# A change to a kernel

A Trainium2 kernel in raw Bass. Each change is traced through the code before it is run; then its result is given, and at the end why.

## The inputs

From the reference program:

~~~python
D_MODEL = 2048
BATCH = 1
SEQ = 512
DEPTH = 1
S5_WIDTH = D_MODEL // 4
S5_GROUP = 16
S5_GROUPS = S5_WIDTH // S5_GROUP
S5_STATE = 64
S5_DT_MIN = 1e-3
S5_DT_MAX = 1e-1
POOL_WIDTH = D_MODEL // 4
POOL_WINDOWS = (2, 4, 8, 16)
POOL_NGROUPS = len(POOL_WINDOWS)
POOL_GROUP = POOL_WIDTH // POOL_NGROUPS
GLA_HEADS = 4
GLA_V_WIDTH = D_MODEL // 2
GLA_K_WIDTH = GLA_V_WIDTH // 2
GLA_DK = GLA_K_WIDTH // GLA_HEADS
GLA_DV = GLA_V_WIDTH // GLA_HEADS
GLA_GATE_RANK = 16
GLA_TAU = 16.0
GLA_CHUNK = 64
MIX_WIDTH = S5_WIDTH + POOL_WIDTH + GLA_V_WIDTH
IN_SPLITS = (S5_WIDTH, POOL_WIDTH, GLA_K_WIDTH, GLA_K_WIDTH, GLA_V_WIDTH, GLA_GATE_RANK, GLA_V_WIDTH)
IN_WIDTH = sum(IN_SPLITS)
D_FF = 5632
CONV_WIDTH = 3
PLE_DIM = 256
EPS = 1e-6
kernel_name = "hymba_s5_pool_gla_hybrid"
~~~

The reference program's inputs, by name, type and shape:

~~~text
x: float32 [1, 512, 2048]
p: float32 [1, 1, 512, 256]
norm_mix_w: float32 [1, 2048]
w_in: float32 [1, 2048, 4112]
s5_a_re: float32 [1, 32, 64]
s5_a_im: float32 [1, 32, 64]
s5_log_dt: float32 [1, 32]
s5_b_re: float32 [1, 32, 64, 16]
s5_b_im: float32 [1, 32, 64, 16]
s5_c_re: float32 [1, 32, 16, 64]
s5_c_im: float32 [1, 32, 16, 64]
s5_d: float32 [1, 512]
s5_w_glu: float32 [1, 512, 512]
s5_b_glu: float32 [1, 512]
pool_w: float32 [1, 4, 128, 128]
pool_scale: float32 [1, 512]
gla_w_a2: float32 [1, 16, 512]
gla_b_a: float32 [1, 512]
gla_norm_w: float32 [1, 256]
w_out: float32 [1, 2048, 2048]
norm_ffn_w: float32 [1, 2048]
w_up: float32 [1, 2048, 11264]
conv_w: float32 [1, 3, 5632]
conv_b: float32 [1, 5632]
w_down: float32 [1, 5632, 2048]
norm_ple_w: float32 [1, 2048]
w_ple: float32 [1, 256, 2048]
w_pg: float32 [1, 2048, 2048]
final_norm_w: float32 [2048]
~~~

## The kernel

This version passes the check below. Parts that the changes do not touch are left out, as marked.

~~~python
from contextlib import ExitStack, contextmanager
import math
import concourse.bass as bass
from concourse import mybir
P = 128
SEQ = 512
D = 2048
KT = D // P
D_FF = 5632
FT = D_FF // P
QUARTERS = 4
QT = FT // QUARTERS
PLE_KT = 2
# ... lines 14 to 17 left out
PAIRS = 16
STATES = 64
POOL_TILES = 4
HEADS = 4
CHUNK = 64
CHUNKS = SEQ // CHUNK
DV = 256
RANK = 16
N_U, N_Q, N_K, N_G, N_V, N_POOL, N_R = 0, 4, 8, 12, 13, 21, 25
IN_TILES = 33
OUT0 = IN_TILES
FFN0 = OUT0 + KT
UP = 2 * QT
PER_QUARTER = UP + KT
PLE0 = FFN0 + QUARTERS * PER_QUARTER
# ... lines 33 to 39 left out
for _name, _n in (("mix", KT), ("ffn", KT), ("ple", KT), ("final", KT), ("d", 4), ("b_glu", 4), ("pscale", 4),
# ... lines 41 to 60 left out
        self.sem, self.at, self.n = sem, 0, 0
# ... lines 62 to 67 left out
def repeat(eng, times, **per):
    start = {k: c.at for k, (c, _) in per.items()}
    seen = {k: c.n for k, (c, _) in per.items()}
    with eng.Fori(0, times) as i:
        for k, (c, m) in per.items():
            c.at = start[k] + i * m
        yield i
    for k, (c, m) in per.items():
        assert c.n - seen[k] == m, (k, c.n - seen[k], m)
        c.at, c.n = start[k] + times * m, seen[k] + times * m
def build(nc, A):
    with ExitStack() as ctx:
        def sb(name, shape, dt=F32, where=ctx):
            return where.enter_context(nc.sbuf_tensor(name, shape, dt))
        def sem(name):
            return ctx.enter_context(nc.semaphore(name))
        xs_hi = sb("xs_hi", [P, KT, SEQ], F32R)
        xs_lo = sb("xs_lo", [P, KT, SEQ], F32R)
        w_raw = [sb(f"w_raw{s}", [P, D]) for s in range(2)]
        w_hi = [sb(f"w_hi{s}", [P, D], F32R) for s in range(2)]
        w_lo = [sb(f"w_lo{s}", [P, D], F32R) for s in range(2)]
        Y = sb("Y", [P, KT, SEQ])
# ... lines 90 to 94 left out
        def par(name, i=0, n=1):
            if isinstance(i, int):
                return params[:, PC[name] + i:PC[name] + i + n]
            return params[:, bass.ds(i + PC[name], n)]
        mix = ExitStack()
# ... lines 100 to 107 stand in the diff
        CM = sb("CM", [P, 2, PAIRS, 32], where=s5)
        s5s = sb("s5s", [P, 17, PAIRS], where=s5)
        turns = sb("turns", [P, SEQ], where=s5)
        prod = sb("prod", [P, SEQ], where=s5)
        st_re = sb("st_re", [P, SEQ], where=s5)
        st_im = sb("st_im", [P, SEQ], where=s5)
        st_t = sb("st_t", [P, SEQ], where=s5)
        s5.close()
        gla = ExitStack()
        log_a = sb("log_a", [P, SEQ], where=gla)
        e_buf = sb("e_buf", [P, SEQ], where=gla)
        k_dec = sb("k_dec", [P, SEQ], where=gla)
        k_tok = sb("k_tok", [P, 4, P], where=gla)
        v_tok = sb("v_tok", [P, 4, DV], where=gla)
        sc = sb("sc", [P, 4, P], where=gla)
        S = sb("S", [P, CHUNKS - 1, DV], where=gla)
        decay = sb("decay", [P, CHUNKS], where=gla)
        gla.close()
        mix.close()
        outp = ExitStack()
        x_res = sb("x_res", [P, KT, SEQ], where=outp)
        outp.close()
        pg = ExitStack()
        ple = sb("ple", [P, KT, SEQ], where=pg)
# ... lines 132 to 140 left out
        conv_in = sb("conv_in", [P, SEQ + 2])
# ... lines 142 to 149 left out
        B_in = [QKV[:, 8 + c, :] for c in range(2)]
        B_bar = [QKV[:, 10 + c, :] for c in range(2)]
        B_prod = QKV[:, 12, :]
        x_sq = [QKV[:, 14 + b, :] for b in range(2)]
        x_ss = QKV[:, 7, :]
        x_var = QKV[:, 6, :]
# ... lines 156 to 159 left out
        x_diag = QKV[:, 5, :]
        bank = [ctx.enter_context(nc.psum_tensor(f"bank{b}", [P, SEQ], F32)) for b in range(8)]
        params_in = sem("params_in")
        x_in = [sem(f"x_in{g}") for g in range(4)]
        sq_used = sem("sq_used")
        s5_in = sem("s5_in")
# ... lines 166 to 172 stand in the diff
        lo_made = sem("lo_made")
        tile_done = sem("tile_done")
        evacuated = sem("evacuated")
# ... lines 176 to 233 left out
        o_norm = sem("o_norm")
        r_silu = sem("r_silu")
        y_gla_made = sem("y_gla_made")
# ... lines 237 to 259 left out
        lo_begun = sem("lo_begun")
        scaled = sem("scaled")
        copied = sem("copied")
        hi_begun = sem("hi_begun")
# ... lines 264 to 266 left out
        W_FULL, W_G, W_DOWN = D, KT * RANK, QT * P
        HALF_Q = PER_QUARTER // 2
        def landed(eng, c, e=0):
            eng.wait_ge(w_in[c % 2], (e + c // 2 + 1) * 16)
        def in_width(n):
            return W_G if n == N_G else W_FULL
        def in_bank(n):
            return n if n < 4 else n % 2
# ... lines 275 to 278 left out
        def _(sp):
            def weights(c, e, src, width, free=True):
                if free:
                    sp.wait_ge(lo_made, 2 * e + c - 1)
                sp.dma_start(w_raw[c % 2][:, 0:width], src).then_inc(w_in[c % 2], 16)
            for n in range(IN_TILES):
                src = A["w_in_g"] if n == N_G else A["w_in"][n - (n > N_G)]
                if n == 0:
                    sp.dma_start(params[:], A["params"]).then_inc(params_in, 16)
                    for g in range(4):
                        gs = slice(X_GROUPS[g], X_GROUPS[g + 1])
                        sp.dma_start(Y[:, gs, :], A["x"][:, gs, :]).then_inc(x_in[g], 16)
                        if g == 0:
                            weights(n, 0, src, D, free=False)
                else:
                    weights(n, 0, src, in_width(n), free=n >= 2)
                if n == 1:
                    sp.dma_start(ident[:], A["ident"]).then_inc(s5_in, 16)
                    sp.dma_start(iota_t[:], A["iota"]).then_inc(s5_in, 16)
                    for c in range(2):
                        sp.dma_start(B_in[c], A["s5_b"][:, c, :]).then_inc(s5_in, 16)
                    sp.dma_start(CM[:], A["s5_c"]).then_inc(s5_in, 16)
                    sp.dma_start(causal[:], A["causal"]).then_inc(a2_in, 16)
                    sp.dma_start(w_a2[:], A["w_a2"]).then_inc(a2_in, 16)
                    sp.dma_start(corr[:], A["corr"]).then_inc(a2_in, 16)
                if n == HEAD_SLOT + 2:
                    sp.wait_ge(states_made, PAIRS)
                    sp.dma_start(Y[:, 12:16, :], A["w_glu"]).then_inc(glu_in, 16)
                if n == HEAD_SLOT + 5:
                    sp.wait_ge(glu_done, 4)
                    sp.dma_start(w_pool, A["w_pool"]).then_inc(wpool_in, 16)
# ... lines 310 to 320 stand in the diff
                        weights(FFN0 + s, q * HALF_Q + i, A["w_up"][q * UP + 2 * i + s], W_FULL)
                with sp.Fori(0, KT // 2) as i:
                    for s in range(2):
                        weights(FFN0 + UP + s, q * HALF_Q + i, A["w_down"][q * KT + 2 * i + s], W_DOWN)
            sp.wait_ge(mid_lo_made, FT)
            for k in range(PLE_KT):
                sp.dma_start(p_raw[k], A["p"][:, k, :]).then_inc(p_in, 16)
            for s in range(2):
                weights(PLE0 + s, 0, A["w_ple"][s], W_FULL)
            with sp.Fori(0, KT // 2) as i:
                for s in range(2):
                    weights(PG0 + s, i, A["w_pg"][2 * i + s], W_FULL)
            for t in range(KT):
                from_pool = t % 3 == 2 and t // 3 < POOL_OUT
                j = t // 3 if from_pool else POOL_OUT + t - min((t + 1) // 3, POOL_OUT)
                sp.wait_ge(*((out_pool_made, j + 1) if from_pool else (out_made, j + 1 - POOL_OUT)))
                sp.dma_start(A["out"][:, j, :], Y[:, j, :]).then_inc(written, 16)
            sp.wait_ge(written, 16 * KT)
        @block.tensor
        def _(pe):
            def product(out, w_h, w_l, x_h, x_l, first, last):
# ... lines 342 to 352 stand in the diff
                        last.then_inc(front_read, 1)
                last.then_inc(tile_done, 1)
            def spread_sum(n_squares, src, out):
# ... lines 356 to 368 left out
            def turn_b():
                pe.wait_ge(bbar_made, 1)
                for c in range(2):
                    for j in range(S5_TILES):
                        js = slice(j * P, (j + 1) * P)
                        t = nc.tensor.transpose(bank[4 + c][:, js], B_bar[c][:, js], ident[:])
                t.then_inc(b_turned, 1)
            def bu(i):
                c, rows = i // 4, slice(32 * (i % 4), 32 * (i % 4) + 32)
# ... lines 378 to 421 left out
            def head_logits(h):
# ... lines 423 to 429 left out
                nc.tensor.matmul(bank[7][:], w_a2[:, h * P:(h + 1) * P], g_lr[:], start=True,
                                 stop=True).then_inc(logits_made, 1)
            def head_turn(h):
# ... lines 433 to 437 left out
                for e in range(2):
                    for j in range(4):
                        js = slice(j * P, (j + 1) * P)
                        m = nc.tensor.transpose(bank[3 + e][:, js], QKV[:, 8 + 2 * h + e, js], ident[:])
                m.then_inc(v_turned, 1)
                pe.wait_ge(kr_made, h + 1)
                if h >= 2:
                    pe.wait_ge(o_norm, h - 1)
                for j in range(4):
                    js = slice(j * P, (j + 1) * P)
                    m = nc.tensor.transpose(bank[2][:, js], QKV[:, 4 + h, js], ident[:])
# ... lines 449 to 453 left out
                for j in range(4):
                    ts = slice(j * P, (j + 1) * P)
                    m = nc.tensor.matmul(bank[5][:, ts], k_dec[:, ts], QKV[:, h, ts], start=True, stop=True)
                m.then_inc(scores_made, 1)
            def head_kv(h):
# ... lines 459 to 464 left out
                for c in range(CHUNKS - 1):
                    rows = slice(CHUNK * (c % 2), CHUNK * (c % 2) + CHUNK)
                    m = nc.tensor.matmul(kv_place(c), k_tok[rows, c // 2, :], v_tok[rows, c // 2, :], start=True, stop=True)
                m.then_inc(kv_made, 1)
            def head_o(h):
                pe.wait_ge(sc_masked, h + 1)
                pe.wait_ge(S_made, h + 1)
                pe.wait_ge(logits_out, min(h + 2, HEADS))
                for e in range(2):
                    es = slice(e * P, (e + 1) * P)
                    for j in range(4):
                        nc.tensor.matmul(bank[6 + e][:, j * P:(j + 1) * P], v_tok[:, j, es], sc[:, j, :],
                                         start=True, stop=False, skip_group_check=True)
                        for c in (2 * j, 2 * j + 1):
                            if c >= 1:
                                ts = slice(c * CHUNK, (c + 1) * CHUNK)
                                m = nc.tensor.matmul(bank[6 + e][:, ts], S[:, c - 1, es], QKV[:, h, ts],
                                                     start=False, stop=c % 2 == 1, skip_group_check=True)
                m.then_inc(o_made, 1)
            def head_norm(h):
                pe.wait_ge(o_squared, h + 1)
                pe.wait_ge(S_made, min(h + 2, HEADS))
                if h >= 1:
                    pe.wait_ge(o_norm, h)
# ... lines 489 to 501 stand in the diff
                        sum_tokens(KT, [x_ss], bank[7], sum_spread)
                    if n == 3 and k == 1:
                        spread(diag_made, 1, x_diag, bank[7], rstd_spread)
                    if k == KT // 2:
                        if n == HEAD_SLOT + 3:
                            glu(3)
                        if n in (HEAD_SLOT + 5, HEAD_SLOT + 7):
# ... lines 509 to 519 stand in the diff
                    read_states(n - READ_SLOT)
                if BU_SLOT <= n < BU_SLOT + PAIRS:
                    bu(n - BU_SLOT)
# ... lines 523 to 538 left out
            for n in (OUT0, OUT0 + 1):
                pe.wait_ge(lo_made, n + 1)
                pe.wait_ge(evacuated, n - 1)
                def before(k, n=n):
                    if n == OUT0:
                        pe.wait_ge(xs_lo_made, KT + k + 1)
                tile(n % 2, bank[n % 2][:], xs_hi, xs_lo, KT, before)
            with pe.Fori(1, KT // 2) as i:
                for s in range(2):
                    pe.wait_ge(lo_made, 2 * i + (OUT0 + s + 1))
                    pe.wait_ge(evacuated, 2 * i + (OUT0 + s - 1))
                    tile((OUT0 + s) % 2, bank[(OUT0 + s) % 2][:], xs_hi, xs_lo, KT, front=s == 1)
            def up_pair(q, i):
                first = isinstance(i, int)
                for s in range(2):
                    n = PER_QUARTER * q + 2 * i + (FFN0 + s)
                    pe.wait_ge(lo_made, n + 1)
                    pe.wait_ge(evacuated, n - 1)
                    def before(k, s=s):
# ... lines 558 to 561 left out
                    tile((FFN0 + s) % 2, bank[(FFN0 + s) % 2][:], xs_hi, xs_lo, KT, before)
            def down_tiles(q):
                with pe.Fori(0, KT // 2) as i:
                    for s in range(2):
                        n = PER_QUARTER * q + 2 * i + (FFN0 + UP + s)
                        pe.wait_ge(lo_made, n + 1)
                        pe.wait_ge(evacuated, n - 1)
                        def before(k, s=s):
                            if s == 0 and k in (0, QT - 1):
                                pe.wait_ge(mid_lo_made, QT * q + (QT - 1 if k == 0 else QT))
                        tile((FFN0 + UP + s) % 2, bank[(FFN0 + UP + s) % 2][:], mid_hi, mid_lo, QT, before)
            up_pair(0, 0)
            with pe.Fori(1, QT) as i:
                up_pair(0, i)
            down_tiles(0)
            with pe.Fori(1, QUARTERS) as q:
                with pe.Fori(0, QT) as i:
# ... lines 579 to 581 left out
            for s in range(2):
                pe.wait_ge(lo_made, PLE0 + s + 1)
                slot = (PLE0 + s) % 2
                for u in range(PLE_PER):
# ... lines 586 to 588 left out
                    for k in range(PLE_KT):
                        ks = slice((u * PLE_KT + k) * P, (u * PLE_KT + k + 1) * P)
                        m = product(bank[3 + j % 4][:], w_hi[slot][:, ks], w_lo[slot][:, ks], p_hi[:, k, :],
# ... lines 592 to 594 left out
            with pe.Fori(0, KT // 2) as i:
                for s in range(2):
                    pe.wait_ge(lo_made, 2 * i + (PG0 + s + 1))
                    pe.wait_ge(evacuated, 2 * i + (PG0 - 2 + s - 1))
                    before = (lambda k: pe.wait_ge(xs_lo_made, 3 * KT + k + 1)) if s == 0 else None
                    tile((PG0 + s) % 2, bank[(PG0 + s) % 2][:], xs_hi, xs_lo, KT, before)
# ... lines 601 to 604 left out
        def _(act):
            link_count = Count(a_link)
            def link(ins):
                act.wait_ge(a_link, link_count.inc(ins))
            def w_half(c, e=0, width=W_FULL, used=0):
# ... lines 610 to 615 stand in the diff
            def x_half(k, gain=None):
                scale = 1.0 if gain is None else par(gain, k)
                nc.scalar.activation(xs_hi[:, k, :], Y[:, k, :], ACT.Identity, scale=scale).then_inc(xs_hi_made, 1)
            def square(src, used, made):
# ... lines 620 to 625 left out
            def trig(i):
                act.wait_ge(turns_made, i + 1)
                if i < 2:
                    act.wait_ge(tile_done, 1)
# ... lines 630 to 650 left out
            def head_tokens(h):
                act.wait_ge(v_turned, h + 1)
                for e in range(2):
                    m = nc.scalar.activation(v_tok[:, :, e * P:(e + 1) * P],
                                             bank[3 + e][:].rearrange("p (j d) -> p j d", j=4), ACT.Copy)
                m.then_inc(v_tok_made, 1)
                act.wait_ge(k_turned, h + 1)
                nc.scalar.activation(k_tok[:], bank[2][:].rearrange("p (j d) -> p j d", j=4),
                                     ACT.Copy).then_inc(k_tok_made, 1)
            def head_out(h):
                act.wait_ge(o_made, h + 1)
                for e in range(2):
                    m = nc.scalar.activation(QKV[:, 8 + 2 * h + e, :], bank[6 + e][:], ACT.Copy)
                m.then_inc(o_out, 1)
                act.wait_ge(o_out, h + 1)
                for e in range(2):
                    m = nc.scalar.activation(QKV[:, h + 4 * e, :], QKV[:, 8 + 2 * h + e, :], ACT.Square)
# ... lines 668 to 675 left out
            def silu_r(k):
                act.wait_ge(evacuated, N_R + k + 1)
                nc.scalar.activation(Y[:, 8 + k, :], Y[:, 8 + k, :], ACT.Silu).then_inc(r_silu, 1)
            act.wait_ge(params_in, 16)
            nc.scalar.activation(s5s[:, 0, :], par("log_dt", 0, PAIRS), ACT.Exp).then_inc(dt_made, 1)
            for g in range(4):
                act.wait_ge(x_in[g], 16)
# ... lines 683 to 694 stand in the diff
                if k >= 2:
                    act.wait_ge(sq_used, k - 1)
                nc.scalar.activation(x_sq[k % 2], Y[:, k, :], ACT.Square).then_inc(squared, 1)
                if k == KT // 2 - 1:
                    w_half(2)
# ... lines 700 to 702 left out
            w_half(3)
            root(0, norm4[:, 1, :], norm4[:, 0, :])
            act.wait_ge(rstd_spread, 1)
            nc.scalar.activation(rstd[:], bank[7][:], ACT.Copy).then_inc(rstd_made, 1)
            for n in range(2, IN_TILES):
                s = n - HEAD_SLOT
                if s == 3:
                    gate_glu(3)
                if s in (5, 7, 9, 10):
# ... lines 712 to 719 stand in the diff
                        nc.scalar.activation(BT[c][:], bank[4 + c][:].rearrange("p (j d) -> p j d", j=4),
                                             ACT.Copy).then_inc(bt_made, 1)
                if BU_SLOT - 1 <= n < BU_SLOT - 1 + PAIRS:
# ... lines 723 to 738 left out
                    silu_r(s - 4)
            silu_r(6)
            act.wait_ge(front_read, 1)
# ... lines 742 to 749 stand in the diff
                elif k < 8:
                    act.wait_ge(y_pool_made, 4)
                else:
                    act.wait_ge(y_gla_made, k - 7)
                x_half(k)
            with act.Fori(0, KT // 2 - 1) as i:
                for s in range(2):
                    w_half(OUT0 + 2 + s, i)
                    square(Y[:, bass.ds(2 * i + s, 1), :], 2 * i + (KT + s), 2 * i + (OUT0 + s + 1))
            w_half(FFN0)
            square(Y[:, KT - 2, :], 2 * KT - 2, FFN0 - 1)
            act.wait_ge(front_read, KT // 2)
            for k in range(KT):
                if k == KT // 2:
                    act.wait_ge(tile_done, FFN0)
                x_half(k, "ffn")
                if k == KT // 2:
                    square(Y[:, KT - 1, :], 2 * KT - 1, FFN0)
                if k == KT - 4:
                    w_half(FFN0 + 1)
            root(1, rstd[:], val[:])
            def up_pair(q, i, width):
                e = q * HALF_Q + i
                f = q * QT + i
                w_half(FFN0 + 2, e, width)
# ... lines 775 to 777 left out
                dst = mid_hi[:, i, :] if isinstance(i, int) else mid_hi[:, bass.ds(i, 1), :]
                nc.scalar.activation(dst, val[:], ACT.Copy).then_inc(mid_hi_made, 1)
                w_half(FFN0 + 3, e, width)
            def quarter(q, last):
                with act.Fori(0, QT - 1) as i:
                    up_pair(q, i, W_FULL)
                up_pair(q, QT - 1, W_DOWN)
                with act.Fori(0, KT // 2 - 1) as i:
                    for s in range(2):
                        w_half(FFN0 + UP + 2 + s, q * HALF_Q + i, W_DOWN)
                        square(Y[:, bass.ds(2 * i + s, 1), :], KT * q + 2 * i + (2 * KT + s),
                               PER_QUARTER * q + 2 * i + (FFN0 + UP + s + 1))
                if last:
                    act.wait_ge(p_in, 16 * PLE_KT)
                    for k in range(PLE_KT):
                        nc.scalar.activation(p_hi[:, k, :], p_raw[k], ACT.Copy).then_inc(p_hi_made, 1)
                for s in range(2):
                    w_half(FFN0 + PER_QUARTER + s, q * HALF_Q)
                    square(Y[:, KT - 2 + s, :], KT * q + (3 * KT - 2 + s), PER_QUARTER * q + (FFN0 + PER_QUARTER - 1 + s))
            with act.Fori(0, QUARTERS - 1) as q:
                quarter(q, False)
            quarter(QUARTERS - 1, True)
            for k in range(KT):
                x_half(k, "ple")
                if k == 10:
                    landed(act, PG0)
                    act.wait_ge(ple_done, PLE_PER)
                    nc.scalar.activation(w_hi[PG0 % 2][:], w_raw[PG0 % 2][:], ACT.Copy).then_inc(hi_made, 1)
                act.wait_ge(ple_done, k + 1)
                nc.scalar.activation(ple[:, k, :], bank[3 + k % 4][:], ACT.Copy).then_inc(ple_out, 1)
            w_first(PG0 + 1)
            root(2, rstd[:], val[:])
            def gate(i, s, last):
                j = 2 * i + s
                if not last:
                    w_half(PG0 + 2 + s, i, used=2)
# ... lines 814 to 817 left out
                src = Y[:, j, :] if isinstance(i, int) else Y[:, bass.ds(j, 1), :]
                nc.scalar.activation(sq[:], src, ACT.Square).then_inc(squared, 1)
            with act.Fori(0, KT // 2 - 1) as i:
# ... lines 821 to 828 left out
            nc.scalar.activation(rstd[:], bank[2][:], ACT.Copy).then_inc(copied, 1)
        @block.vector
        def _(dve):
            tt, ts, stt = nc.vector.tensor_tensor, nc.vector.tensor_scalar, nc.vector.scalar_tensor_tensor
            links = Count(v_link)
            def link(ins):
                dve.wait_ge(v_link, links.inc(ins))
            def w_rest(c, e=0, width=W_FULL):
# ... lines 837 to 842 stand in the diff
                if gain is None:
                    ins = tt(xs_lo[:, k, :], Y[:, k, :], hi, ALU.subtract)
                else:
                    ins = stt(xs_lo[:, k, :], Y[:, k, :], par(gain, k), hi, ALU.mult, ALU.subtract)
                ins.then_inc(xs_lo_made, 1)
# ... lines 848 to 857 left out
            def rms(n, spread, v):
                dve.wait_ge(sum_spread, n + 1)
                ts(v, spread[:], 1.0 / D, EPS, ALU.mult, ALU.add).then_inc(var_made, 1)
# ... lines 861 to 863 left out
            def rms_small(src, scale, made, root, diag, n, dst, between=None):
# ... lines 865 to 868 left out
                dve.wait_ge(root, n)
                link(newton(y, v, t))
                tt(dst.rearrange("p (j t) -> p j t", t=P), ident[:].unsqueeze(1).to_broadcast([P, 4, P]),
# ... lines 872 to 878 stand in the diff
                    dst = QKV[:, n - N_Q, :]
                elif n == N_G:
                    dst = g_lr[:]
                elif n < N_POOL:
                    dst = QKV[:, 8 + n - N_V, :]
                elif n < N_R:
# ... lines 885 to 891 left out
                tt(dst, bank[in_bank(n)][0:m, :], rstd[0:m, :], ALU.mult).then_inc(evacuated, 1)
            def find_turns(i):
# ... lines 894 to 899 left out
                link(ts(turns[:], turns[:], TO_INT, None, ALU.subtract))
                link(stt(turns[:], iota_t[:], col[1], turns[:], ALU.mult, ALU.subtract))
                link(stt(turns[:], iota_t[:], col[2], turns[:], ALU.mult, ALU.add))
                ts(turns[:], turns[:], 0.5, -0.5, ALU.min, ALU.max).then_inc(turns_made, 1)
            def rotate_scan(i):
# ... lines 905 to 918 left out
                link(tt(im, im, prod[:], ALU.subtract))
# ... lines 920 to 924 left out
            def head_gate(h):
# ... lines 926 to 928 left out
                link(stt(log_a[:], log_a[:], 0.0, e_buf[:], ALU.min, ALU.subtract))
                for c in range(CHUNKS):
                    ts_ = slice(c * CHUNK, (c + 1) * CHUNK)
# ... lines 932 to 935 left out
                last = log_a[:, CHUNK - 1:SEQ:CHUNK].unsqueeze(2).to_broadcast([P, CHUNKS, CHUNK])
                tt(chunks(k_tail), last, chunks(log_a[:]), ALU.subtract).then_inc(diff_made, 1)
            def head_scale(h):
                q, k = QKV[:, h, :], QKV[:, 4 + h, :]
# ... lines 940 to 963 left out
            def head_rms(h):
                dve.wait_ge(o_summed, h + 1)
                rms_small(bank[2], 1.0 / DV, o_var, o_root, o_diag, h + 1, QKV[:, h, :])
                if h == HEADS - 1:
                    for k in range(KT // 4):
                        x_rest(k, 1)
                dve.wait_ge(o_spread, h + 1)
                for e in range(2):
                    o = QKV[:, 8 + 2 * h + e, :]
                    m = stt(o, o, par("gla_w", e), bank[2][:], ALU.mult, ALU.mult)
                m.then_inc(o_norm, 1)
                dve.wait_ge(o_norm, h + 1)
            def gate_r(k):
                dve.wait_ge(r_silu, k + 1)
                tt(Y[:, 8 + k, :], Y[:, 8 + k, :], QKV[:, 8 + k, :], ALU.mult).then_inc(y_gla_made, 1)
# ... lines 979 to 983 left out
            a_re, a_im, inverse, square = par("a_re", 0, PAIRS), par("a_im", 0, PAIRS), s5s[:, 13, :], s5s[:, 16, :]
            dve.wait_ge(params_in, 16)
            link(tt(inverse, a_re, a_re, ALU.mult))
            link(tt(square, a_im, a_im, ALU.mult))
            link(tt(inverse, inverse, square, ALU.add))
            nc.vector.reciprocal(inverse, inverse).then_inc(inverse_made, 1)
            for g in range(4):
# ... lines 991 to 1002 stand in the diff
                dve.wait_ge(sq_used, k + 1)
                if k == KT // 2 - 1:
                    w_rest(2)
            dve.wait_ge(s5_in, 80)
            dve.wait_ge(sum_spread, 1)
            rms_small(bank[7], 1.0 / D, var_made, root_made, diag_made, 1, x_diag, between=lambda: w_rest(3))
# ... lines 1009 to 1011 left out
            for n in range(2, IN_TILES):
                s = n - HEAD_SLOT
                if s == 3:
                    dve.wait_ge(glu_sig, 4)
# ... lines 1016 to 1028 stand in the diff
                if s in (4, 6):
                    scale_pool(s - 4)
                if s == 0:
                    dve.wait_ge(y_added, 4)
                    nc.vector.memset(sc[:], 0.0).then_inc(sc_zeroed, 1)
# ... lines 1034 to 1041 stand in the diff
                    rotate_scan(n - BU_SLOT)
                if READ_SLOT + 3 <= n < READ_SLOT + PAIRS and (n - READ_SLOT) % 4 == 3:
                    add_skip((n - READ_SLOT) // 4)
                if s in (0, 2, 4, 6):
                    head_scale(s // 2)
                if s in (1, 3, 5, 7):
                    head_mask((s - 1) // 2)
# ... lines 1049 to 1063 stand in the diff
                tt(row(Y), row(x_res), out, ALU.add).then_inc(evacuated, 1)
                if follow is not None:
# ... lines 1066 to 1073 stand in the diff
            add_x(KT // 2 - 1, 0, (FFN0,))
            for k in range(KT // 2):
                x_rest(k, 2, "ffn")
            add_x(KT // 2 - 1, 1, None, square=False)
            for k in range(KT // 2, KT):
                x_rest(k, 2, "ffn")
# ... lines 1080 to 1098 stand in the diff
                dve.wait_ge(evacuated, n + (FFN0 + 2))
                dve.wait_ge(silu_made, f + 1)
                tt(val[:], val[:], silu_g[:], ALU.mult).then_inc(mid_made, 1)
                dve.wait_ge(mid_hi_made, f + 1)
                if isinstance(i, int):
                    hi, lo, v = mid_hi[:, i, :], mid_lo[:, i, :], val[:]
                else:
                    hi, lo = mid_hi[:, bass.ds(i, 1), :], mid_lo[:, bass.ds(i, 1), :]
                    v = val[:].unsqueeze(1)
                tt(lo, v, hi.bitcast(F32), ALU.subtract).then_inc(mid_lo_made, 1)
                dve.wait_ge(mid_lo_made, f + 1)
                w_rest(FFN0 + 3, e, width)
            def add_down(q, i, s, follow, width):
                j = 2 * i + s
                n = PER_QUARTER * q + j
                dve.wait_ge(tile_done, n + (FFN0 + UP + 1))
                out = bank[(FFN0 + UP + s) % 2][:]
                if isinstance(i, int):
                    y = Y[:, j, :]
                else:
                    y, out = Y[:, bass.ds(j, 1), :], out.unsqueeze(1)
                tt(y, y, out, ALU.add).then_inc(evacuated, 1)
                w_rest(follow, q * HALF_Q + (i if width == W_DOWN else 0), width)
                add_square(KT * q + j + 2 * KT)
            def quarter(q, last):
                with repeat(dve, QT - 1, links=(links, 2)) as i:
# ... lines 1125 to 1127 left out
                with repeat(dve, KT // 2 - 1, links=(links, 0)) as i:
                    for s in range(2):
                        add_down(q, i, s, FFN0 + UP + 2 + s, W_DOWN)
                if last:
                    for k in range(PLE_KT):
                        dve.wait_ge(p_hi_made, k + 1)
                        tt(p_lo[:, k, :], p_raw[k], p_hi[:, k, :].bitcast(F32), ALU.subtract).then_inc(p_lo_made, 1)
                for s in range(2):
                    add_down(q, KT // 2 - 1, s, FFN0 + PER_QUARTER + s, W_FULL)
            with repeat(dve, QUARTERS - 1, links=(links, 2 * QT + 1)) as q:
                quarter(q, False)
            quarter(QUARTERS - 1, True)
            for k in range(KT):
                x_rest(k, 3, "ple")
                if k == 10:
                    w_rest(PG0)
            w_rest(PG0 + 1)
            rms(2, bank[2], val[:])
            link(nc.vector.memset(ss[:], 0.0))
            def add_gated(i, s, follow, square=True):
                j = 2 * i + s
                dve.wait_ge(tile_done, j + (PG0 - 2 + 1))
                tt(conv_acc[:], bank[(PG0 + s) % 2][:], rstd[:], ALU.mult).then_inc(evacuated, 1)
                if follow is not None:
                    w_rest(*follow)
                if isinstance(i, int):
                    y, g, v, gate = Y[:, j, :], ple[:, j, :], val[:], conv_acc[:]
                else:
                    y, g = Y[:, bass.ds(j, 1), :], ple[:, bass.ds(j, 1), :]
# ... lines 1157 to 1160 left out
                if square:
                    dve.wait_ge(h_made, j + 1)
                    add_square(j + (2 + QUARTERS) * KT)
            with repeat(dve, KT // 2 - 1, links=(links, 2)) as i:
                for s in range(2):
                    add_gated(i, s, (PG0 + 2 + s, i))
            for s in range(2):
                add_gated(KT // 2 - 1, s, None, square=s == 0)
# ... lines 1169 to 1174 left out
        def _(pool):
            tt, ts = nc.gpsimd.tensor_tensor, nc.gpsimd.tensor_scalar
            links = Count(p_link)
            def link(ins):
                pool.wait_ge(p_link, links.inc(ins))
            def s5_constants():
# ... lines 1181 to 1187 left out
                link(ts(c[4], c[4], TO_INT, None, ALU.subtract))
# ... lines 1189 to 1198 left out
                link(ts(c[7], c[7], TO_2_16, None, ALU.subtract))
                tt(c[8], c[6], c[7], ALU.subtract).then_inc(step_split, 1)
# ... lines 1201 to 1214 left out
                link(tt(c[15], c[15], c[16], ALU.subtract))
# ... lines 1216 to 1222 left out
                link(tt(B_bar[0], B_bar[0], B_prod, ALU.subtract))
# ... lines 1224 to 1228 left out
            for i in range(PAIRS):
# ... lines 1230 to 1235 left out
                link(tt(st_re[:], st_re[:], st_t[:], ALU.subtract))
# ... lines 1237 to 1242 left out
            for g in range(POOL_TILES):
# ... lines 1244 to 1249 left out
                    link(nc.gpsimd.tensor_copy(dst[:, 0:sh], src[:, 0:sh]))
                    src = dst
                link(nc.gpsimd.tensor_scalar(src, src, 0.5 ** (g + 1), None, ALU.mult))
# ... lines 1253 to 1258 stand in the diff
                tt(Y[:, j, :], Y[:, j, :], rstd[:], ALU.mult).then_inc(out_pool_made, 1)
INPUTS = ["x", "p", "params", "ident", "corr", "iota", "causal", "s5_b", "s5_c", "w_in", "w_in_g", "w_a2", "w_glu",
          "w_pool", "w_out", "w_up", "w_down", "w_ple", "w_pg"]
def lay_out(x, p, norm_mix_w, w_in, s5_a_re, s5_a_im, s5_log_dt, s5_b_re, s5_b_im, s5_c_re, s5_c_im, s5_d,
            s5_w_glu, s5_b_glu, pool_w, pool_scale, gla_w_a2, gla_b_a, gla_norm_w, w_out, norm_ffn_w, w_up,
            conv_w, conv_b, w_down, norm_ple_w, w_ple, w_pg, final_norm_w):
    import numpy as np
# ... lines 1266 to 1275 left out
    out["w_in"] = tiles(np.concatenate([wi[:, a:b] for a, b in order], axis=1))
    out["w_in_g"] = tiles(wi[:, 3072:3088], RANK)[0]
    out["w_out"] = tiles(w_out[0])
    up = w_up[0]
    out["w_up"] = np.stack([tiles(up[:, :D_FF]), tiles(up[:, D_FF:])], axis=1).reshape(2 * FT, P, D)
    out["w_down"] = np.concatenate([tiles(w_down[0][q * QT * P:(q + 1) * QT * P]) for q in range(QUARTERS)])
    out["w_pg"] = tiles(w_pg[0])
# ... lines 1283 to 1289 stand in the diff
    out["params"] = np.concatenate(
        [cols(norm_mix_w[0]), cols(norm_ffn_w[0]), cols(norm_ple_w[0]), cols(final_norm_w), cols(s5_d[0]),
         cols(s5_b_glu[0]), cols(pool_scale[0]), cols(gla_b_a[0]), cols(gla_norm_w[0]), cols(conv_b[0]),
         conv_w[0].reshape(3, FT, P).transpose(2, 1, 0).reshape(P, 3 * FT), states(s5_a_re[0]),
         states(s5_a_im[0]), states(dt)], axis=1)
    def blocks(a):
        b = np.zeros((2, STATES, PAIRS, 2, 16), a.dtype)
# ... lines 1297 to 1299 left out
    out["s5_b"] = np.concatenate([blocks(s5_b_re[0]), blocks(s5_b_im[0])], axis=1).reshape(P, 2, SEQ)
    out["s5_c"] = np.concatenate([blocks(s5_c_re[0].transpose(0, 2, 1)), blocks(s5_c_im[0].transpose(0, 2, 1))],
                                 axis=1)
    corr = [[2.0 ** (g + 1) / min(t + 1, 2 ** (g + 1)) for t in range(16)] for g in range(POOL_TILES)]
    corr = np.broadcast_to(np.array(corr, np.float32).reshape(1, 64), (P, 64))
    out["corr"] = corr.reshape(P, POOL_TILES, 16)
    out["ident"] = np.eye(P, dtype=np.float32)
    out["iota"] = np.broadcast_to(np.arange(SEQ, dtype=np.float32), (P, SEQ))
    s, t = np.arange(P)[:, None], np.arange(P)[None, :]
    out["causal"] = ((s <= t) & (s // CHUNK == t // CHUNK)).astype(np.uint32)
    return {k: np.ascontiguousarray(v) for k, v in out.items()}
def kernel(**inputs):
    import numpy as np
    from concourse import bacc
    from concourse.bass_utils import run_bass_kernel_spmd
    arrays = lay_out(**{k: np.asarray(v) for k, v in inputs.items()})
    nc = bacc.Bacc("TRN2", target_bir_lowering=False, num_devices=1)
    A = {n: nc.dram_tensor(f"in_{n}", arrays[n].shape, mybir.dt.from_np(arrays[n].dtype), kind="ExternalInput").ap()
         for n in INPUTS}
    A["out"] = nc.dram_tensor("out_h", (P, KT, SEQ), F32, kind="ExternalOutput").ap()
    build(nc, A)
    r = run_bass_kernel_spmd(nc, [{f"in_{n}": arrays[n] for n in INPUTS}], core_ids=[0])
    out = r.results[0]["out_h"]
    return np.asarray(out).transpose(2, 1, 0).reshape(1, SEQ, D)
~~~

## The check

Each version is built for the chip and then run in the instruction-level simulator with its race detector on. The run must end, and the outputs must be finite and agree with the reference within bounds. A version can fail by a data race, a semaphore race, a deadlock, NaN or inf, wrong values, a read of memory that it has not written, or a refusal by the build. The simulator fills memory that was never written with NaN and refuses most reads of bytes that still belong to an earlier tile.

## Change 1, to the kernel above

~~~diff
--- before.py
+++ after.py
@@ -100,8 +100,8 @@
         QKV = sb("QKV", [P, KT, SEQ], where=mix)
         corr = sb("corr_sb", [P, POOL_TILES, 16], where=mix)
         causal = sb("causal_sb", [P, P], U32, mix)
-        w_a2 = sb("w_a2_sb", [RANK, SEQ], where=mix)
-        g_lr = sb("g_lr", [RANK, SEQ], where=mix)
+        w_a2 = sb("w_a2_sb", [2 * RANK, SEQ], where=mix)
+        g_lr = sb("g_lr", [2 * RANK, SEQ], where=mix)
         s5 = ExitStack()
         iota_t = sb("iota_t", [P, SEQ], where=s5)
         BT = [sb(f"BT{c}", [P, S5_TILES, P], where=s5) for c in range(2)]
@@ -166,7 +166,7 @@
         wpool_in = sem("wpool_in")
         a2_in = sem("a2_in")
         glu_in = sem("glu_in")
-        xres_in = [sem(f"xres_in{g}") for g in range(4)]
+        xres_in = sem("xres_in")
         p_in = sem("p_in")
         w_in = [sem(f"w_landed{s}") for s in range(2)]
         hi_made = sem("hi_made")
@@ -310,11 +310,11 @@
             for s in range(2):
                 weights(OUT0 + s, 0, A["w_out"][s], W_FULL)
             sp.wait_ge(y_gla_made, 2 * HEADS)
-            for g in range(4):
-                sp.dma_start(x_res[:, 4 * g:4 * g + 4, :], A["x"][:, 4 * g:4 * g + 4, :]).then_inc(xres_in[g], 16)
+            sp.dma_start(x_res[:, 0:2, :], A["x"][:, 0:2, :]).then_inc(xres_in, 16)
             with sp.Fori(1, KT // 2) as i:
                 for s in range(2):
                     weights(OUT0 + s, i, A["w_out"][2 * i + s], W_FULL)
+                sp.dma_start(x_res[:, bass.ds(2 * i, 2), :], A["x"][:, bass.ds(2 * i, 2), :]).then_inc(xres_in, 16)
             with sp.Fori(0, QUARTERS) as q:
                 with sp.Fori(0, QT) as i:
                     for s in range(2):
@@ -342,11 +342,17 @@
                 nc.tensor.matmul(out, w_h, x_h, start=first, stop=False)
                 nc.tensor.matmul(out, w_h, x_l, start=False, stop=False)
                 return nc.tensor.matmul(out, w_l, x_h, start=False, stop=last)
-            def tile(slot, out, x_h, x_l, kts, before=None, m=P, front=False):
+            def rank_tile(slot, out):
+                for k in range(KT):
+                    w = w_hi[slot][:, 2 * k * RANK:2 * (k + 1) * RANK]
+                    nc.tensor.matmul(out, w, xs_hi[:, k, :], start=k == 0, stop=False)
+                    last = nc.tensor.matmul(out, w, xs_lo[:, k, :], start=False, stop=k == KT - 1)
+                last.then_inc(tile_done, 1)
+            def tile(slot, out, x_h, x_l, kts, before=None, front=False):
                 for k in range(kts):
                     if before is not None:
                         before(k)
-                    ks = slice(k * m, (k + 1) * m)
+                    ks = slice(k * P, (k + 1) * P)
                     last = product(out, w_hi[slot][:, ks], w_lo[slot][:, ks], x_h[:, k, :], x_l[:, k, :],
                                    k == 0, k == kts - 1)
                     if front and k == kts // 2 - 1:
@@ -489,13 +495,13 @@
                 sum_tokens(0, [QKV[:, h, :], QKV[:, 4 + h, :]], bank[2], o_summed)
             norm_slot = [HEAD_SLOT + 5, HEAD_SLOT + 7, HEAD_SLOT + 9, HEAD_SLOT + 10]
             for n in range(IN_TILES):
-                pe.wait_ge(*((lo_begun, 1) if n == 0 else (lo_made, n + 1)))
+                pe.wait_ge(*((lo_begun, n + 1) if n < 2 else (lo_made, n + 1)))
                 if n >= 4:
                     pe.wait_ge(evacuated, n - 1)
                 def before(k, n=n):
+                    if n < 2 and k == KT // 2:
+                        pe.wait_ge(lo_made, n + 1)
                     if n == 0:
-                        if k == KT // 2:
-                            pe.wait_ge(lo_made, 1)
                         pe.wait_ge(xs_lo_made, k + 1)
                     if n == 2 and k == 8:
                         pe.wait_ge(ones_set, 1)
@@ -509,11 +515,13 @@
                             mix_pool(n - HEAD_SLOT - 4)
                         if n in norm_slot:
                             head_norm(norm_slot.index(n))
-                    if k == KT - 4 and n in norm_slot:
+                    if n in norm_slot and k == (KT - 4 if n == IN_TILES - 1 else KT - 1):
                         h = norm_slot.index(n)
                         spread(o_diag, h + 1, QKV[:, h, :], bank[2], o_spread)
-                m = RANK if n == N_G else P
-                tile(n % 2, bank[in_bank(n)][0:m, :], xs_hi, xs_lo, KT, before, m, front=n == IN_TILES - 1)
+                if n == N_G:
+                    rank_tile(n % 2, bank[in_bank(n)][0:2 * RANK, :])
+                else:
+                    tile(n % 2, bank[in_bank(n)][:], xs_hi, xs_lo, KT, before, front=n == IN_TILES - 1)
                 if n == 3:
                     turn_b()
                 if READ_SLOT <= n < READ_SLOT + PAIRS:
@@ -610,6 +618,18 @@
                 landed(act, c, e)
                 act.wait_ge(tile_done, 2 * e + (c - 1 - used))
                 nc.scalar.activation(w_hi[c % 2][:, 0:width], w_raw[c % 2][:, 0:width], ACT.Copy).then_inc(hi_made, 1)
+            def w_half_halves(n):
+                landed(act, n)
+                for half in range(2):
+                    hs = slice(half * D // 2, (half + 1) * D // 2)
+                    nc.scalar.activation(w_hi[n][:, hs], w_raw[n][:, hs],
+                                         ACT.Copy).then_inc((hi_begun, hi_made)[half], 1)
+            def w_half_rank():
+                landed(act, N_G)
+                act.wait_ge(tile_done, N_G - 1)
+                w = w_hi[N_G % 2][:, 0:2 * W_G].rearrange("p (k e m) -> p k e m", e=2, m=RANK)
+                raw = w_raw[N_G % 2][:, 0:W_G].rearrange("p (k m) -> p k m", m=RANK)
+                nc.scalar.activation(w[:, :, 0, :], raw, ACT.Copy).then_inc(hi_made, 1)
             def w_first(c):
                 landed(act, c)
                 nc.scalar.activation(w_hi[c % 2][:], w_raw[c % 2][:], ACT.Copy).then_inc(hi_made, 1)
@@ -683,12 +703,8 @@
                 for k in range(X_GROUPS[g], X_GROUPS[g + 1]):
                     x_half(k, "mix")
                 if g == 0:
-                    landed(act, 0)
-                    for half in range(2):
-                        hs = slice(half * D // 2, (half + 1) * D // 2)
-                        nc.scalar.activation(w_hi[0][:, hs], w_raw[0][:, hs],
-                                             ACT.Copy).then_inc((hi_begun, hi_made)[half], 1)
-            w_first(1)
+                    w_half_halves(0)
+            w_half_halves(1)
             act.wait_ge(exp_in, 1)
             nc.scalar.activation(s5s[:, 3, :], s5s[:, 1, :], ACT.Exp).then_inc(size_made, 1)
             for k in range(KT):
@@ -712,8 +728,10 @@
                     head_root(min((s - 5) // 2, 3) if s < 10 else 3)
                 if s in (0, 2, 4, 6):
                     head_soft(s // 2)
-                if n < IN_TILES - 1:
-                    w_half(n + 2, width=in_width(n + 2))
+                if n + 2 == N_G:
+                    w_half_rank()
+                elif n < IN_TILES - 1:
+                    w_half(n + 2)
                 if n == 3:
                     act.wait_ge(b_turned, 1)
                     for c in range(2):
@@ -742,8 +760,8 @@
             for k in range(KT):
                 if k == KT // 2:
                     act.wait_ge(tile_done, IN_TILES)
+                if k == KT - 2:
                     silu_r(7)
-                if k == KT - 4:
                     w_half(IN_TILES + 1)
                 if k < 4:
                     act.wait_ge(y_s5_made, 4)
@@ -837,6 +855,17 @@
                 dve.wait_ge(hi_made, 2 * e + (c + 1))
                 tt(w_lo[c % 2][:, 0:width], w_raw[c % 2][:, 0:width], w_hi[c % 2][:, 0:width].bitcast(F32),
                    ALU.subtract).then_inc(lo_made, 1)
+            def w_rest_halves(n):
+                for half in range(2):
+                    dve.wait_ge((hi_begun, hi_made)[half], n + 1)
+                    hs = slice(half * D // 2, (half + 1) * D // 2)
+                    tt(w_lo[n][:, hs], w_raw[n][:, hs], w_hi[n][:, hs].bitcast(F32),
+                       ALU.subtract).then_inc((lo_begun, lo_made)[half], 1)
+            def w_rest_rank():
+                dve.wait_ge(hi_made, N_G + 1)
+                w = w_hi[N_G % 2][:, 0:2 * W_G].rearrange("p (k e m) -> p k e m", e=2, m=RANK)
+                raw = w_raw[N_G % 2][:, 0:W_G].rearrange("p (k m) -> p k m", m=RANK)
+                tt(w[:, :, 1, :], raw, w[:, :, 0, :].bitcast(F32), ALU.subtract).then_inc(lo_made, 1)
             def x_rest(k, stage, gain=None):
                 dve.wait_ge(xs_hi_made, stage * KT + k + 1)
                 hi = xs_hi[:, k, :].bitcast(F32)
@@ -872,7 +901,7 @@
                    y.unsqueeze(2).to_broadcast([P, 4, P]), ALU.mult).then_inc(diag, 1)
             def evacuate(n):
                 dve.wait_ge(tile_done, n + 1)
-                m = RANK if n == N_G else P
+                m = 2 * RANK if n == N_G else P
                 if n < N_Q:
                     dst = Y[:, n, :]
                 elif n < N_G:
@@ -991,12 +1020,8 @@
                 for k in range(X_GROUPS[g], X_GROUPS[g + 1]):
                     x_rest(k, 0, "mix")
                 if g == 0:
-                    for half in range(2):
-                        dve.wait_ge((hi_begun, hi_made)[half], 1)
-                        hs = slice(half * D // 2, (half + 1) * D // 2)
-                        tt(w_lo[0][:, hs], w_raw[0][:, hs], w_hi[0][:, hs].bitcast(F32),
-                           ALU.subtract).then_inc((lo_begun, lo_made)[half], 1)
-            w_rest(1)
+                    w_rest_halves(0)
+            w_rest_halves(1)
             for k in range(KT):
                 dve.wait_ge(squared, k + 1)
                 tt(x_ss, x_ss, x_sq[k % 2], ALU.add).then_inc(sq_used, 1)
@@ -1016,13 +1041,13 @@
                     for j in range(4):
                         tt(Y[:, j, :], Y[:, j, :], glu_gate[j], ALU.mult).then_inc(y_s5_made, 1)
                     dve.wait_ge(y_s5_made, 4)
+                if s in (5, 7, 9, 10):
+                    head_rms((s - 5) // 2 if s < 10 else 3)
                 if s in (5, 7):
                     scale_pool(s - 4)
-                if s in (5, 7, 9, 10):
-                    head_rms((s - 5) // 2 if s < 10 else 3)
                 if n == IN_TILES - 1:
-                    for k in range(KT // 4, KT // 2):
-                        x_rest(k, 1)
+                    x_rest(KT // 4, 1)
+                    x_rest(KT // 4 + 1, 1)
                 evacuate(n)
                 if s in (2, 4, 6, 8):
                     head_state((s - 2) // 2)
@@ -1034,8 +1059,10 @@
                     dve.wait_ge(sc_zeroed, 1)
                 if s in (0, 2, 4, 6):
                     head_gate(s // 2)
-                if n < IN_TILES - 1:
-                    w_rest(n + 2, width=in_width(n + 2))
+                if n + 2 == N_G:
+                    w_rest_rank()
+                elif n < IN_TILES - 1:
+                    w_rest(n + 2)
                 if BU_SLOT - 1 <= n < BU_SLOT - 1 + PAIRS:
                     find_turns(n - BU_SLOT + 1)
                 if BU_SLOT <= n < BU_SLOT + PAIRS:
@@ -1049,15 +1076,14 @@
                 if s in (5, 7, 9):
                     gate_r(s - 5)
                     gate_r(s - 4)
-            for k in range(KT // 2, KT):
-                if k == KT - 2:
-                    gate_r(6)
-                    gate_r(7)
+            for k in range(KT // 4 + 2, KT):
                 x_rest(k, 1)
             w_rest(IN_TILES + 1)
             link(nc.vector.memset(ss[:], 0.0))
             def add_x(i, s, follow, square=True):
                 j = 2 * i + s
+                if s == 0:
+                    dve.wait_ge(xres_in, 16 * i + 16)
                 dve.wait_ge(tile_done, j + (OUT0 + 1))
                 row = (lambda a: a[:, j, :]) if isinstance(i, int) else (lambda a: a[:, bass.ds(j, 1), :])
                 out = bank[(OUT0 + s) % 2][:] if isinstance(i, int) else bank[(OUT0 + s) % 2][:].unsqueeze(1)
@@ -1066,8 +1092,6 @@
                     w_rest(*follow)
                 if square:
                     add_square(j + KT)
-            for g in range(4):
-                dve.wait_ge(xres_in[g], 16)
             with repeat(dve, KT // 2 - 1, links=(links, 0)) as i:
                 for s in range(2):
                     add_x(i, s, (OUT0 + 2 + s, i))
@@ -1080,19 +1104,19 @@
                 if k == KT // 2 + 1:
                     add_square(2 * KT - 1)
             w_rest(FFN0 + 1)
+            link(nc.vector.memset(conv_in[:], 0.0))
             rms(1, bank[2], val[:])
-            link(nc.vector.memset(conv_in[:], 0.0))
             def up_pair(q, i, width):
                 e, f = q * HALF_Q + i, q * QT + i
                 n = PER_QUARTER * q + 2 * i
                 dve.wait_ge(tile_done, n + (FFN0 + 1))
                 tt(conv_in[:, 2:], bank[FFN0 % 2][:], rstd[:], ALU.mult).then_inc(evacuated, 1)
+                w_rest(FFN0 + 2, e, width)
                 dve.wait_ge(evacuated, n + (FFN0 + 1))
                 link(ts(conv_acc[:], conv_in[:, 2:], par("conv_w", 3 * f + 2), par("conv_b", f), ALU.mult, ALU.add))
                 link(stt(conv_acc[:], conv_in[:, 1:SEQ + 1], par("conv_w", 3 * f + 1), conv_acc[:], ALU.mult, ALU.add))
                 stt(conv_acc[:], conv_in[:, 0:SEQ], par("conv_w", 3 * f), conv_acc[:], ALU.mult,
                     ALU.add).then_inc(conv_made, 1)
-                w_rest(FFN0 + 2, e, width)
                 dve.wait_ge(conv_made, f + 1)
                 dve.wait_ge(tile_done, n + (FFN0 + 2))
                 tt(val[:], bank[(FFN0 + 1) % 2][:], rstd[:], ALU.mult).then_inc(evacuated, 1)
@@ -1253,6 +1277,10 @@
                 link(tt(src[:, 0:16], src[:, 0:16], corr[:, g, :], ALU.mult))
                 tt(z, src, z, ALU.subtract).then_inc(pooled, 1)
                 pool.wait_ge(pooled, g + 1)
+            pool.wait_ge(o_norm, HEADS)
+            for k in (6, 7):
+                pool.wait_ge(r_silu, k + 1)
+                tt(Y[:, 8 + k, :], Y[:, 8 + k, :], QKV[:, 8 + k, :], ALU.mult).then_inc(y_gla_made, 1)
             pool.wait_ge(scaled, POOL_OUT)
             pool.wait_ge(copied, 1)
             for j in range(POOL_OUT):
@@ -1283,7 +1311,7 @@
     out["w_ple"] = tiles(w_ple[0]).reshape(2, PLE_PER, P, PLE_KT * P).transpose(0, 2, 1, 3).reshape(2, P, D)
     out["w_glu"] = s5_w_glu[0].reshape(S5_TILES, P, SEQ).transpose(1, 0, 2)
     out["w_pool"] = pool_w[0].transpose(1, 0, 2).reshape(P, POOL_TILES * P)
-    out["w_a2"] = gla_w_a2[0]
+    out["w_a2"] = np.concatenate([gla_w_a2[0]] * 2)
     def states(a):
         return a.reshape(PAIRS, 2 * STATES).T
     dt = np.repeat(s5_log_dt[0][:, None], STATES, axis=1)
~~~

### Trace

1. Hunks in order.
- `w_a2`, `g_lr`: 16 to 32 partitions.
- `xres_in`: four semaphores become one.
- SP: the four x_res loads become one before the loop (columns 0:2) and one per trip, `bass.ds(2 * i, 2)`, all on `xres_in`.
- PE: `rank_tile` is added; `tile` loses `m`; tiles 0 and 1 start on `lo_begun`; the spread moves to k=15 except in tile 32.
- ACT: `w_half_halves`, `w_half_rank`; tile 1 is split in halves; `silu_r(7)` and `w_half(34)` go to k=14.
- DVE: `w_rest_halves`, `w_rest_rank`; `evacuate` uses 32 rows for N_G; `head_rms` goes ahead of `scale_pool`; x_rest 4 and 5 in tile 32, then 6..15; `gate_r(6)` and `gate_r(7)` leave; `add_x` waits `xres_in`, `16 * i + 16`; the `conv_in` memset and one `w_rest` move.
- Pool: takes gating 6 and 7 and their `y_gla_made` increments.
- Host: `w_a2` is stacked twice.

2. Rank tile layout. N_G = 12, slot 0. ACT writes `w[:, :, 0, :]`, columns 32k..32k+15, and DVE writes `w[:, :, 1, :]`, columns 32k+16..32k+31, for k = 0..15, so 512 columns are filled. PE reads `2 * k * RANK:2 * (k + 1) * RANK`: 0:32 for k=0, 256:288 for k=8, 480:512 for k=15. Rows 0..15 of the output hold W_hi·x and rows 16..31 hold W_lo·x. `g_lr` gets all 32 rows, and the stacked `w_a2` contracts over 32 rows, adding the two parts. The host array is [32, 512], matching the destination. Start is set only at k=0's first matmul. The arithmetic agrees.

3. Does slot 0 get overwritten early? `w_half_rank` waits `tile_done` 11, so tile 10, the previous user, has finished. DVE waits `hi_made` 13. PE waits `lo_made` 13. ACT's next slot 0 write, chunk 14, waits `tile_done` 13. `rank_tile` never calls `before`. The printed conditions there name n = 0, 1, 2, 3 and slots relative to HEAD_SLOT. Tile 32 is printed as the special case of `norm_slot`, whose last entry is HEAD_SLOT+10, which suggests HEAD_SLOT = 22; its definition is left out. On that value nothing is due in tile 12.

4. Halves of tiles 0 and 1. For n=0, DVE waits `hi_begun` 1 then `hi_made` 1; for n=1, 2 and 2. Each semaphore has one producing engine. PE waits `lo_begun` n+1 before k=0 and `lo_made` n+1 at k=8; columns 0:1024 serve k=0..7. SP's chunk 2 waits `lo_made` 1, which follows both halves of chunk 0, and chunk 3 waits 2. Closed by those waits.

5. Can the moved gating deadlock or let `y_gla_made` be met by the wrong increment? DVE makes increments 1..6 in `gate_r(0..5)`, the last pair at s=9. Pool waits `o_norm` 4, produced by `head_rms(3)` at s=10, later on the DVE queue, so Pool's increments come after all six. Pool then waits `r_silu` 7 and 8. ACT reaches k=8 after `tile_done` 33 and needs values 1..6 through k=13. At k=14 it runs `silu_r(7)`, which waits `evacuated` 33. DVE reaches `evacuate(32)` after x_rest 4 and 5, whose halves ACT makes before its `tile_done` 33 wait. Pool then supplies 7 and 8. No cycle. The operands are SBUF, legal for Pool.

6. Tail of the front phase. DVE's x_rest(14) and (15) need ACT's halves, which need Pool's two gates. `w_half(34)` comes before x_half(14), and `w_rest(34)` follows x_rest(15); neither waits on the other backwards. In the norm slots, DVE enters `head_rms` before `scale_pool`. PE's `head_norm` follows its `mix_pool` within k=8, and the diag spread at k=15 is issued before the tile ends. The waits inside `mix_pool` are left out; the printed order shows no cycle. The `conv_in` memset keeps its link count, and the moved `w_rest` only needs an ACT half that precedes it there.

7. Is the x_res region free? SP waits `y_gla_made` 8 before the first load. That value includes Pool's reads of QKV 14 and 15, and `silu_r(7)` stands behind `evacuated` 33. The remaining loads come later on SP. The overlay of QKV is guarded for these reads.

8. Does `xres_in` count one DMA at a time? Load 0 is issued after `y_gla_made` 8. Trip i=1 issues weights for chunks 35 and 36, then load 1. The last of its waits is `sp.wait_ge(lo_made, 2 * e + c - 1)` with e=1, c=34: `lo_made` 35. That is met by `w_rest(34)`, which precedes the DVE loop and therefore precedes `dve.wait_ge(xres_in, 16)` in add_x(0,0). Chunk 34 was itself issued before load 0, so its landing says nothing about load 0. SP never waits on `xres_in`. Loads 0 and 1 can both be in flight when DVE waits for 16.

9. A middle trip, i=4: its second weight waits `lo_made` 41, made by chunk 40, the follow of add_x(2,1). Load 4 can be issued before add_x(3,0) waits for 64, the value meant for loads 0..3. Load 3 need not have landed: `lo_made` 41 comes from chunk 40, issued before load 3, and is made in add_x(2,1), before add_x(3,0) waits for 64. The last load, i=7, waits `lo_made` 47, made in add_x(5,1), before add_x(6,0) waits for 112. Only the final wait, 128 for all eight, counts every load in full.

10. Would SP queue order close this? The Trainium skill on DMA states that completion is not FIFO per issuing engine, and that two DMAs in flight sharing one semaphore can let a threshold pass before the earlier one has fully landed. Each load is split over several SDMA engines whose +1 increments are independent. Thus part of load 1's sixteen can replace missing increments of load 0 at the wait for 16, and `tt(row(Y), row(x_res), out, ALU.add)` may read columns not yet written. The former code used one semaphore per group, with one load each.

11. Do other shared semaphores behave alike? `w_in` is per slot, and each reload waits for `lo_made`, behind the previous landing. `s5_in` is waited at 80, all five DMAs; `p_in` at 32, both; `written` at 256, all. `xres_in` alone is waited at intermediate totals with later loads unordered.

12. Weighing. Rank packing, halves, Pool gating and the moved waits hold on the printed lines. The fault expected first is `xres_in`: the wait for 16 in add_x(0,0) can be met by increments of load 1 with load 0 incomplete. The unordered read of x_res follows from the same cause, but the ambiguous wait comes first. The forecast is a semaphore race reported by the detector, even if simulated timing would land the data in time.

Verdict before the run: it fails with a semaphore race (chance of passing: 12 in 100).

### Result

The version failed with a semaphore race.

~~~text
SemaphoreRace: DVE (I-6606) waits for semaphore $110 xres_in >= 16, which can be met by SP (I-138) (incremented it to 16) and also by SP (I-170) (incremented it to 32): on hardware the wait may pass after either.
~~~

## Trying a fix

Step 8 found this: DVE I-6606 is the wait for `xres_in` >= 16, SP I-138 likely load 0 and SP I-170 load 1. A repair must order each load after the earlier loads' increments; SP waiting for `16 * i` does so for every trip.

~~~diff
--- before.py
+++ after.py
@@ -315,4 +315,5 @@
                 for s in range(2):
                     weights(OUT0 + s, i, A["w_out"][2 * i + s], W_FULL)
+                sp.wait_ge(xres_in, 16 * i)
                 sp.dma_start(x_res[:, bass.ds(2 * i, 2), :], A["x"][:, bass.ds(2 * i, 2), :]).then_inc(xres_in, 16)
             with sp.Fori(0, QUARTERS) as q:
~~~

Before trip i, exactly i loads have been issued, so SP's wait for `16 * i` counts all of them. Load i then increments after every increment that DVE's wait for the same total counts. SP waits only on its own transfers, so no cycle arises. The remaining risk is a second fault that this message hid, such as one in the Pool gating or the moved waits beside left-out lines; the trace found none. Chance of passing: 82 in 100.

The patched version passed the check.

The run shows the semaphore race gone and no second fault. It neither tests each hunk alone nor ran on a chip. The added `sp.wait_ge(xres_in, 16 * i)` cures the fault and gives up overlap: each later load, and SP's work queued behind it, waits until the earlier loads have landed. "SP waits only on its own transfers" is true of that line alone: `weights` still waits `lo_made`. The sentence "A repair must order each load after the earlier loads' increments" is too strict: a load is also safe when it is issued after each DVE wait that does not count it, and a semaphore for each load would serve as well.

## Why change 1 failed

The deciding rule is on the Trainium skill's DMA page: completion is not FIFO per issuing engine, and two DMAs in flight that share a semaphore can pass an early threshold. A chip could therefore add x_res columns that have not landed. Before the change, each of four semaphores counted one load, so a value of 16 meant that this load was complete.

The trace in hindsight. Steps 8, 9 and 10 decided it and hold: step 8 for the first wait, step 9 for the later thresholds 64 and 112 (the last `lo_made` waits before loads 4 and 7 are 41, from chunk 40, and 47, from chunk 46), and step 10 for the chip's rule.

Step 3 inferred HEAD_SLOT = 22, and step 6 left the waits inside `mix_pool` open; the lines that would settle them are left out. The patched version keeps the rank tile, the halves, the Pool gating and the moved waits, and passed. That clears them together, for the simulated check only.

To carry over. When several DMA loads are merged onto one semaphore with rising thresholds, find for each threshold the wait that keeps the next load on that semaphore from being issued before the earlier loads have landed or the consumer's wait has passed. A wait on another semaphore helps only if its increment comes after one of those two.
